# A change to a kernel

A Trainium2 kernel in Tile. Each change is traced through the code before it is run; then its result is given, and at the end why.

## The inputs

From the reference program:

~~~python
D_MODEL = 1024
BATCH = 1
SEQ = 1024
DEPTH = 1
DEC_BATCH = 1
DEC_SEQ = 32
PAST_LEN = 256
CHUNK = 64
GLA_HEADS = 4
GLA_DK = 64
GLA_DV = 128
GLA_LR = 16
GLA_GATE_TAU = 16.0
GDN_HEADS = 4
GDN_DK = 128
GDN_DV = 128
CONV_W = 4
GLA_QK = GLA_HEADS * GLA_DK
GLA_V = GLA_HEADS * GLA_DV
GDN_QK = GDN_HEADS * GDN_DK
GDN_V = GDN_HEADS * GDN_DV
GDN_QKV = 2 * GDN_QK + GDN_V
D_MIX = GLA_V + GDN_V
IN_SIZES = (GLA_QK, GLA_QK, GLA_V, GLA_LR, GLA_V, GDN_QKV, GDN_HEADS, GDN_HEADS, GDN_V)
N_IN = GLA_QK * 2 + GLA_V * 2 + GLA_LR + GDN_QKV + 2 * GDN_HEADS + GDN_V
PEER_HEADS = 8
PEER_QDIM = 256
PEER_HALF = PEER_QDIM // 2
N_KEYS = 128
N_EXPERTS = N_KEYS * N_KEYS
PEER_TOPK = 16
PEER_BLOCK = 256
NORM_EPS = 1e-6
kernel_name = "hymba_gla_gdn_peer_stream_step"
_drawn_inputs = setup_inputs
def setup_inputs(seed: int = 0) -> dict:
    key = jax.random.key(seed)
    ks = jax.random.split(key, 24)
    f32 = jnp.float32
    nrm = lambda k, shape, scale: jax.random.normal(k, shape, f32) * scale
    dt = jnp.exp(jax.random.uniform(ks[12], (DEPTH, GDN_HEADS), f32, math.log(1e-3), math.log(1e-1)))
    return {
        "x_prompt": nrm(ks[0], (BATCH, SEQ, D_MODEL), 1.0),
        "x_sample": nrm(ks[1], (DEC_BATCH, DEC_SEQ, D_MODEL), 1.0),
        "state_gla": nrm(ks[2], (DEPTH, DEC_BATCH, GLA_HEADS, GLA_DK, GLA_DV), 0.1),
        "state_gdn": nrm(ks[3], (DEPTH, DEC_BATCH, GDN_HEADS, GDN_DK, GDN_DV), 0.1),
        "state_gdn_conv": nrm(ks[4], (DEPTH, DEC_BATCH, CONV_W - 1, GDN_QKV), 1.0),
        "norm_mix_w": 1.0 + nrm(ks[5], (DEPTH, D_MODEL), 0.02),
        "w_in": nrm(ks[6], (DEPTH, D_MODEL, N_IN), D_MODEL ** -0.5),
        "gla_w_gk2": nrm(ks[7], (DEPTH, GLA_LR, GLA_QK), GLA_LR ** -0.5),
        "gla_b_gk": nrm(ks[8], (DEPTH, GLA_QK), 0.1),
        "gla_norm_w": 1.0 + nrm(ks[9], (DEPTH, GLA_DV), 0.02),
        "gdn_conv_w": nrm(ks[10], (DEPTH, CONV_W, GDN_QKV), CONV_W ** -0.5),
        "gdn_a_log": jnp.log(jax.random.uniform(ks[11], (DEPTH, GDN_HEADS), f32, 1.0, 16.0)),
        "gdn_dt_bias": jnp.log(jnp.expm1(dt)),
        "gdn_norm_w": 1.0 + nrm(ks[13], (DEPTH, GDN_DV), 0.02),
        "w_out": nrm(ks[14], (DEPTH, D_MIX, D_MODEL), D_MIX ** -0.5),
        "norm_ffn_w": 1.0 + nrm(ks[15], (DEPTH, D_MODEL), 0.02),
        "peer_wq": nrm(ks[16], (DEPTH, D_MODEL, PEER_HEADS * PEER_QDIM), D_MODEL ** -0.5),
        "peer_k1": nrm(ks[17], (DEPTH, PEER_HEADS, N_KEYS, PEER_HALF), PEER_HALF ** -0.5),
        "peer_k2": nrm(ks[18], (DEPTH, PEER_HEADS, N_KEYS, PEER_HALF), PEER_HALF ** -0.5),
        "peer_u": nrm(ks[19], (DEPTH, N_EXPERTS, D_MODEL), D_MODEL ** -0.5),
        "peer_v": nrm(ks[20], (DEPTH, N_EXPERTS, D_MODEL), D_MODEL ** -0.5),
        "norm_final_w": 1.0 + nrm(ks[21], (D_MODEL,), 0.02),
    }
def setup_inputs(seed=0):
    import zlib
    import numpy as np
    out = dict(_drawn_inputs(seed))
    spreads = {}
    factors = {'gla_norm_w': 6.87,
     'gdn_norm_w': 7.304,
     'norm_ffn_w': 8.0,
     'peer_wq': 4.343,
     'peer_k1': 4.385,
     'peer_k2': 4.439,
     'peer_u': 4.698,
     'peer_v': 4.214,
     'norm_final_w': 2.745}
    for name, (base, spread) in spreads.items():
        noise = np.random.default_rng([zlib.crc32(name.encode()), seed]).standard_normal(out[name].shape)
        drawn = base * np.exp(spread * noise) if base else spread * noise
        out[name] = __import__('jax').numpy.asarray(drawn.astype(out[name].dtype))
    for name, factor in factors.items():
        out[name] = (out[name] * factor).astype(out[name].dtype)
    return out
~~~

## The kernel

This version passes the check below. Parts that the changes do not touch are left out, as marked.

~~~python
# ... lines 1 to 4 stand in the diff
from concourse import mybir
from concourse._compat import with_exitstack
from concourse.masks import make_identity
F32 = mybir.dt.float32
F32R = mybir.dt.float32r
I32 = mybir.dt.int32
U32 = mybir.dt.uint32
U8 = mybir.dt.uint8
# ... lines 13 to 17 left out
P = 128
D = 1024
KB = D // P
SEQ = 1024
DEC = 32
NT = SEQ // P
NTOK = SEQ + DEC
TILES = list(range(NT)) + ["S"]
# ... lines 26 to 28 left out
NCAND = 50
LENS = [16, 8, 5, 4, 3, 2, 2, 2]
OFFS = [0, 16, 24, 29, 33, 36, 38, 40, 42, 43, 44, 45, 46, 47, 48, 49]
PROJ = [[0, 1, "S"], [2, 3, 4], [5, 6, 7]]
GROUPS = [[0], [1, "S"], [2, 3], [4, 5], [6, 7]]
# ... lines 34 to 46 stand in the diff
@with_exitstack
def layer_kernel(ctx: ExitStack, tc: tile.TileContext, A: dict):
    nc = tc.nc
    mm = nc.tensor.matmul
    const = ctx.enter_context(tc.tile_pool(name="const", bufs=1))
    dram = ctx.enter_context(tc.tile_pool(name="dram", bufs=1, space=bass.MemoryType.DRAM))
    psum = ctx.enter_context(tc.tile_pool(name="psum", bufs=1, space=bass.MemoryType.PSUM))
    gs = ctx.enter_context(tc.tile_pool(name="gs", bufs=1, side="right"))
    rctx = ExitStack()
    rt = rctx.enter_context(tc.tile_pool(name="rt", bufs=1))
    mctx = ExitStack()
    mc = mctx.enter_context(tc.tile_pool(name="mc", bufs=1))
    mx = mctx.enter_context(tc.tile_pool(name="mx", bufs=1))
    nbank = [0]
    def bank(name, stream=None):
        if stream is None:
            nbank[0] += 1
            stream = ("rt", "gla", "rt", "gla", "gdA", "gdB")[nbank[0] % 6]
        return psum.tile([P, 512], F32, name=name, tag=stream, bufs=1 if stream in ("gdA", "gdB") else 2)
# ... lines 66 to 92 left out
    def ntok(t):
        return DEC if t == "S" else P
    xres, h2d, xdram = {}, {}, {}
    h2Td = dram.tile([P, KB, len(DENSE) * P], F32, name="h2Td")
    where, d_sm, d_qk, d_cv, d_tm = {}, [], [], [], []
    for g, ts in enumerate(PROJ):
        for i, t in enumerate(ts):
            where[t] = g, i
        n = i * P + ntok(t)
        d_sm.append(dram.tile([64, n], F32, name=f"d_sm{g}"))
        d_qk.append(dram.tile([P, 4, n], F32, name=f"d_qk{g}"))
        d_cv.append(dram.tile([P, 12, n], F32, name=f"d_cv{g}"))
        d_tm.append(dram.tile([3, n, 512], F32, name=f"d_tm{g}"))
# ... lines 106 to 119 left out
    def transpose_rows(dst, off, src, n, halves=(0, 1), stream=None):
        for half in halves:
            p = bank("ptr", stream)
            for j in range(4):
                b = (half * 4 + j if len(halves) == 2 else j) * P
                nc.tensor.transpose(p[:, j * P:j * P + n], src[:n, b:b + P],
                                    ident[:n, :n])
            nc.scalar.copy(dst[:, half * 4:half * 4 + 4, off:off + n],
                           p.rearrange("p (j t) -> p j t", j=4)[:, :, :n])
# ... lines 129 to 139 left out
    for g, ts in enumerate(PROJ):
        aA.append(mc.tile([P, len(ts), 4], F32, name=f"aA{g}"))
        egA.append(mc.tile([P, len(ts), 12], F32, name=f"egA{g}"))
        nrA.append(mc.tile([P, len(ts), 20], F32, name=f"nrA{g}"))
# ... lines 144 to 147 left out
    def frame_gates(g, p1, smT, dtb, nexa):
        ni = len(PROJ[g])
        a, eg = aA[g], egA[g]
# ... lines 151 to 154 left out
        for i0, i1, n in pieces(g):
# ... lines 156 to 162 left out
        e = p1.tile(S3, F32, name="ge")
# ... lines 164 to 180 left out
    def frame_norms(g, p1, ss, ib):
        ni = len(PROJ[g])
        nr = nrA[g]
        for i0, i1, n in pieces(g):
# ... lines 185 to 194 left out
    pk = {}
    def project(g):
        tiles = PROJ[g]
        ni = len(tiles)
        N = (ni - 1) * P + ntok(tiles[-1])
        first, last = g == 0, g == len(PROJ) - 1
        sample = tiles[-1] == "S"
# ... lines 202 to 222 left out
        for i, t in enumerate(tiles):
# ... lines 224 to 230 left out
            for half in range(2):
# ... lines 232 to 235 left out
                ks = slice(half * 4, half * 4 + 4)
# ... lines 237 to 247 left out
        def row_tile():
            return p1.tile([P, 3 * P], F32, name="row", bufs=2)
        if first:
            cw = pk["cw"] = p1.tile([P, 12, 4], F32, name="cw")
            nc.scalar.dma_start(cw, A["convw"])
            pk["gw"] = p1.tile([P, 2, P], F32, name="gw")
# ... lines 254 to 256 left out
            pk["hist"] = p1.tile([P, 12, 3], F32, name="hist")
            nc.vector.memset(pk["hist"], 0.0)
            pk["tails"] = p1.tile([P, 12, 3], F32, name="tails")
# ... lines 260 to 274 left out
        for u in range(16):
# ... lines 276 to 285 left out
            ci = p1.tile([P, 3 * P + 3], F32, name="ci", bufs=1)
# ... lines 287 to 299 left out
            if b < 8:
                sq = p1.tile([P, 3 * P], F32, name="sq", bufs=1)
                nc.scalar.activation(sq[:, :L], row[:, :L], AF.Square)
                pn = bank("pn", "rt")
                for i, t in enumerate(tiles):
                    n, o = ntok(t), i * P + (3 if t == "S" else 0)
                    mm(pn[:n, i:i + 1], sq[:, o:o + n], ones[:, 0:1], start=True, stop=True)
                for i0, i1, n in pieces(g):
                    nc.scalar.copy(ss[:n, i0:i1, b], pn[:n, i0:i1])
            if b == 7:
                frame_norms(g, p1, ss, ib)
            nc.scalar.dma_start(d_cv[g][:, b, 0:nf], row[:, 0:nf])
            if sample:
                nc.scalar.dma_start(d_cv[g][:, b, nf:], row[:, nf + 3:L])
            yield None
        for u in range(6):
            c, hf = divmod(u, 2)
            acc = [pbank("ptm") for _ in range((ni + 1) // 2)]
            ps = [acc[i // 2][:, (i % 2) * 256:(i % 2) * 256 + 256] for i in range(ni)]
            for kh in range(4):
                w = chunk(A["win_t"][u, kh])
                for i, t in enumerate(tiles):
                    n = ntok(t)
                    for k in range(2):
                        kb = kh * 2 + k
                        mm3(ps[i][:n], (hh[:, kb, i * P:i * P + n], hl[:, kb, i * P:i * P + n]), (w[0][:, k], w[1][:, k]),
                            kb == 0 and i % 2 == 0, kb == KB - 1, skip_group_check=True)
                yield None
            for i, t in enumerate(tiles):
                n = ntok(t)
                o = p1.tile([P, 256], F32, name="o", bufs=2)
# ... lines 331 to 334 left out
                    o3 = o[:n].rearrange("p (h e) -> p h e", h=2)
                    nc.vector.tensor_tensor(o3, o3, bc(gw[:n, c - 1, None, :], [n, 2, P]), op=ALU.mult)
                nc.scalar.dma_start(d_tm[g][c, i * P:i * P + n, hf * 256:(hf + 1) * 256], o[:n])
            yield None
        if sample:
# ... lines 340 to 365 stand in the diff
            nc.sync.dma_start(xres[t][:ntok(t)], A["xs"] if t == "S" else A["xp"][t * P:(t + 1) * P, :])
        for half in range(8):
            w = rt.tile([P, KB, P], F32, name="wch", tag="wqb", bufs=4)
            nc.sync.dma_start(w, A["wout"][half])
            for t in tiles:
                n = ntok(t)
                p = bank("pwo", "rt")
                for kb in range(KB):
# ... lines 374 to 379 stand in the diff
            nc.scalar.dma_start(xdram[t], xres[t][:n])
    def route(tiles):
        offs = {}
        N = 0
        for t in tiles:
            offs[t] = N
            N += ntok(t)
        h2T = rt.tile([P, KB, N], F32, name="h2T", bufs=1)
        nffn = rt.tile([P, D], F32, name="nffn", tag="wqb", bufs=4)
        nc.scalar.dma_start(nffn, bass.AP(tensor=A["nffn"].tensor, offset=A["nffn"].offset, ap=[[0, P], [1, D]]))
        for t in tiles:
            n = ntok(t)
# ... lines 392 to 394 left out
            transpose_rows(h2T, offs[t], h2, n, stream="rt")
            if t in DENSE:
                i = DENSE.index(t)
# ... lines 398 to 401 left out
        vt = {t: rt.tile([P, 16, 16], F32, name="vt", bufs=2) for t in tiles}
        it = {t: rt.tile([P, 16, 16], U16, name="it", bufs=2) for t in tiles}
        for b in range(16):
            w = rt.tile([P, KB + 1, P], F32, name="wqb", tag="wqb", bufs=4)
            nc.sync.dma_start(w, A["wq"][b])
            p = bank("pq", "rt")
            for kb in range(KB):
                mm(p[:, :N], w[:, kb, :], h2T[:, kb, :], start=(kb == 0), stop=(kb == KB - 1))
            qb = rt.tile([P, N], F32, name="qb", bufs=2)
            nc.scalar.copy(qb, p[:, :N])
            ps = bank("psc", "rt")
            for i, t in enumerate(tiles):
                n = ntok(t)
                mm(ps[:n, i * P:(i + 1) * P], qb[:, offs[t]:offs[t] + n], w[:, KB, :], start=True, stop=True)
            for i, t in enumerate(tiles):
                n = ntok(t)
                sc = rt.tile([P, P], F32, name="sc", bufs=2)
                nc.scalar.copy(sc[:n], ps[:n, i * P:(i + 1) * P])
                sc2 = rt.tile([P, P], F32, name="sc2", bufs=2)
                nc.vector.max(vt[t][:n, b, 0:8], sc[:n])
                nc.vector.max_index(it[t][:n, b, 0:8], vt[t][:n, b, 0:8], sc[:n])
# ... lines 423 to 486 stand in the diff
                mm(pa[h % 2][:n, c * w:(c + 1) * w], kh[r:r + 64, c, :], qh[r:r + 64, c, :], start=True, stop=True)
            for h in range(4):
                src = pa[h % 2][:n, (h // 2) * w:(h // 2 + 1) * w]
                dst, msk = att[:n, h, :], lmu[:n, (lv if lv >= 0 else 7), :n]
                if lv >= 0:
                    src = src.rearrange("p (b x) -> p b x", x=s)
                    dst = dst.rearrange("p (b x) -> p b x", x=2 * s)[:, :, s:]
# ... lines 494 to 509 stand in the diff
               start=True, stop=True)
        for c in range(2):
            nc.vector.scalar_tensor_tensor(S[:, c, :], S[:, c, :], eG[:, c, n - 1:n], pS[:, c * P:(c + 1) * P],
# ... lines 513 to 519 stand in the diff
            mix = mx.tile([P, 512], F32, name="mix")
        ss = mx.tile([P, 4], F32, name="hn_ss" + which, bufs=1)
        junk = mx.tile([P, P], F32, name="hn_junk" + which)
        for h in range(4):
            nc.scalar.activation(junk[:n], o[h], AF.Square, accum_out=ss[:n, h:h + 1])
        if rq is not None:
            nc.vector.tensor_tensor(ss[:n], ss[:n], rq[:n, 4:8], op=ALU.mult)
        nc.scalar.activation(ss[:n], ss[:n], AF.Ln, bias=eps[:n], scale=1.0 / 128)
        nc.scalar.activation(ss[:n], ss[:n], AF.Exp, scale=-0.5)
        if rq is not None:
            nc.vector.tensor_tensor(ss[:n], ss[:n], rq[:n, 0:4], op=ALU.mult)
        for h in range(4):
            nc.vector.scalar_tensor_tensor(mix[:n, h * P:(h + 1) * P], o[h],
# ... lines 533 to 588 stand in the diff
            def upd(x, p, half):
                xv = x[:n].rearrange("p h (b x) -> p (h b) x", x=2 * s)[:, :, half * s:(half + 1) * s]
# ... lines 591 to 597 stand in the diff
                    mm(p3[:n, h * w:(h + 1) * w], XT[:n, h, :], blk(T1[:n, h, :], 0), start=True, stop=True)
            for h in range(4):
                mm(p2[:n, h * w:(h + 1) * w], T1[:n, h, :], blk(XT[:n, h, :], 1), start=True, stop=True)
            if lv < nlv - 1:
# ... lines 602 to 608 stand in the diff
            S = mx.tile([P, 4, P], F32, name="s2_S", tag="w2k", bufs=W2)
            nc.scalar.dma_start(S, A["sgdn"].rearrange("h d e -> d h e"))
# ... lines 611 to 617 stand in the diff
            nc.tensor.transpose(pk[:n, h * P:(h + 1) * P], cv[:, 4 + h, :], ident)
        kt = mx.tile(H4, F32, name="kt", tag="w2k", bufs=W2)
        nc.scalar.copy(kt[:n], pk[:n].rearrange("p (h d) -> p h d", h=4))
        yield None
        pv = bank("pdv", "gdB")
        for h in range(4):
            nc.tensor.transpose(pv[:n, h * P:(h + 1) * P], cv[:, 8 + h, :], ident)
        vy = mx.tile(H4, F32, name="vy", tag="w2k", bufs=W2)
        nc.vector.tensor_tensor(vy[:n], pv[:n].rearrange("p (h d) -> p h d", h=4),
                                bc(nr[:n, 8:12, None], [n, 4, P]), op=ALU.mult)
        yield None
        p = bank("pks", "gdB")
        for h in range(4):
            mm(p[:n, h * P:(h + 1) * P], cv[:, 4 + h, :], S[:, h, :], start=True, stop=True)
        ry = vy
        for h in range(4):
            nc.vector.scalar_tensor_tensor(ry[:n, h, :], p[:n, h * P:(h + 1) * P], eg[:n, h:h + 1], vy[:n, h, :],
                                           op0=ALU.mult, op1=ALU.subtract)
        yield None
        py = bank("py", "gdB")
        for h in range(4):
            mm(py[:n, h * P:(h + 1) * P], XT[:n, h, :], ry[:n, h, :], start=True, stop=True)
        z = mx.tile(H4, F32, name="z", tag="w2k", bufs=W2)
        nc.vector.tensor_tensor(z[:n], py[:n].rearrange("p (h d) -> p h d", h=4), bc(nbr2[:n, :, None], [n, 4, P]),
                                op=ALU.mult)
        zd = mx.tile(H4, F32, name="zd", tag="w2k", bufs=W2)
        nc.vector.tensor_tensor(out=zd[:n], in0=z[:n], in1=bc(eg[:n, 4:8, None], [n, 4, P]), op=ALU.mult)
        yield None
        p = bank("pqs", "gdB")
        for h in range(4):
            mm(p[:n, h * P:(h + 1) * P], cv[:, h, :], S[:, h, :], start=True, stop=True)
        o = mx.tile([P, 512], F32, name="od", tag="w2k", bufs=W2)
        o3 = o.rearrange("p (h d) -> p h d", h=4)
        nc.vector.tensor_tensor(o3[:n], p[:n].rearrange("p (h d) -> p h d", h=4), bc(eg[:n, 0:4, None], [n, 4, P]),
                                op=ALU.mult)
        yield None
        p = bank("pqz", "gdB")
        for h in range(4):
            mm(p[:n, h * P:(h + 1) * P], QK[:n, h, :], z[:n, h, :], start=True, stop=True)
        nc.vector.tensor_tensor(o[:n], o[:n], p[:n], op=ALU.add)
        yield None
        p = bank("pds", "gdB")
        for h in range(4):
            mm(p[:, h * P:(h + 1) * P], kt[:n, h, :], zd[:n, h, :], start=True, stop=True)
        for h in range(4):
            nc.vector.scalar_tensor_tensor(S[:, h, :], S[:, h, :], eg[:, 8 + h:9 + h], p[:, h * P:(h + 1) * P],
                                           op0=ALU.mult, op1=ALU.add)
        yield None
        if t == "S":
            nc.scalar.dma_start(A["o_gdn_s"].rearrange("h d e -> d h e"), S)
        head_norm(n, [o[:n, h * P:(h + 1) * P] for h in range(4)], nr, g2, o)
        yield None
        transpose_rows(mixT[t], 0, o, n, halves=[1], stream="gdB")
    def select(t, vt, it):
        n = ntok(t)
# ... lines 673 to 696 left out
        i1 = rt.tile([P, 8, 16], U16, name="i1", bufs=4)
        nc.scalar.copy(i1[:n], bc(i4[:n, :, 0, 0:1], S3))
        base = rt.tile([P, 8, 16], F32, name="base")
        nc.vector.memset(base, 0.0)
        for q in range(1, 16):
            nc.vector.copy_predicated(i1[:n], M4[:n, q - 1], bc(i4[:n, :, 0, q:q + 1], S3))
# ... lines 703 to 714 left out
        i2 = rt.tile([P, 8, 16], U16, name="i2", bufs=4)
        nc.scalar.copy(i2[:n], T[:n, :, :, 0])
        gate = (rt if t in DENSE else gs).tile([P, P], F32, name="gate", bufs=4 if t in DENSE else 5)
        g3 = gate.rearrange("p (h k) -> p h k", h=8)
        nc.vector.tensor_tensor(g3[:n], sc[:n], bc(sc[:n, :, 0:1], [n, 8, 16]), op=ALU.subtract)
        nc.scalar.activation(gate[:n], gate[:n], AF.Exp)
        gsum = rt.tile([P, 8], F32, name="gsum")
        nc.vector.tensor_reduce(out=gsum[:n], in_=g3[:n], axis=AX.X, op=ALU.add)
        nc.vector.reciprocal(gsum[:n], gsum[:n])
# ... lines 724 to 730 stand in the diff
        nc.scalar.copy(ff[:, 1, :], i2)
        p = bank("pgt", "gla")
        nc.tensor.transpose(p[:, 0:P], ff[:, 0, :], ident)
        nc.tensor.transpose(p[:, P:2 * P], ff[:, 1, :], ident)
        nc.tensor.transpose(p[:, 2 * P:3 * P], gate, ident)
        fw = gx.tile([P, 3, P], F32, name="gmf")
        nc.scalar.copy(fw, p[:, :3 * P].rearrange("p (a t) -> p a t", a=3))
        f1, f2, gT = [fw[:, i, :] for i in range(3)]
        neg = gx.tile([P, 2, P], F32, name="neg")
        nf1, ngT = neg[:, 0, :], neg[:, 1, :]
        nc.scalar.mul(nf1, f1, -1.0)
        nc.scalar.mul(ngT, gT, -1.0)
        for ch in range(P // GT):
            st = gx.tile([P, P, GT], F32, name="gst", bufs=2)
            for q in range(GT // 4):
                t0 = ch * GT + q * 4
                Aq = gx.tile([P, 4, P], F32, name="gA", tag="gab", bufs=4)
                Bq = gx.tile([P, 4, P], F32, name="gB", tag="gab", bufs=4)
                nc.vector.tensor_tensor(Bq, bc(iota128[:, None, :], [P, 4, P]), bc(f2[:, t0:t0 + 4, None], [P, 4, P]),
                                        op=ALU.is_equal)
                if GA[q % 4] == "a":
                    for j in range(4):
                        c = slice(t0 + j, t0 + j + 1)
                        nc.scalar.activation(Aq[:, j, :], iota128, AF.Abs, bias=nf1[:, c])
                        nc.scalar.activation(Aq[:, j, :], Aq[:, j, :], AF.Relu, scale=ngT[:, c], bias=gT[:, c])
                elif GA[q % 4] == "d":
                    for j in range(4):
                        nc.vector.tensor_scalar(Aq[:, j, :], iota128, f1[:, t0 + j:t0 + j + 1],
                                                gT[:, t0 + j:t0 + j + 1], op0=ALU.is_equal, op1=ALU.mult)
                else:
                    nc.vector.tensor_tensor(Aq, bc(iota128[:, None, :], [P, 4, P]),
                                            bc(f1[:, t0:t0 + 4, None], [P, 4, P]), op=ALU.is_equal)
                    for j in range(4):
                        nc.scalar.activation(Aq[:, j, :], Aq[:, j, :], AF.Copy, scale=gT[:, t0 + j:t0 + j + 1])
                pm = bank("pgm", ("gla", "gdA", "gla", "gdB")[q % 4])
                for j in range(4):
# ... lines 767 to 772 stand in the diff
        hl = dn.tile([P, KB, M], F32R, name="hl")
        hh = dn.tile([P, KB, M], F32R, name="hh")
        hp = []
        for kb in range(KB):
            hx = dn.tile([P, M], F32, name="hx", tag="w", bufs=2)
            nc.sync.dma_start(hx, h2Td[:, kb, :])
            hp.append(split(hh[:, kb, :], hl[:, kb, :], hx))
        return hp
    def dense(hp):
        M = len(DENSE) * P
        acc = []
        for t in DENSE:
            a = dv.tile([P, D], F32, name=f"acc{t}")
            nc.scalar.dma_start(a, xdram[t])
            acc.append(a)
        vrows = A["v"].rearrange("(a b) d -> b a d", b=P)
        for j in range(P // CB):
            G = dv.tile([P, len(DENSE), P // GT, CB, GT], F32, name="G", bufs=2)
            nc.sync.dma_start(G, gd[:, j].rearrange("p t c (b f) -> p t c b f", b=CB))
            ws, vs = [], []
            for b in range(CB):
                blk = j * CB + b
                ux = dv.tile([P, KB, P], F32, name="ux", tag="vx", bufs=4)
                nc.sync.dma_start(ux, A["ut"][blk])
                uh = dv.tile([P, KB, P], F32R, name="uh", bufs=2)
                ul = dv.tile([P, KB, P], F32R, name="ul", bufs=2)
                u = split(uh, ul, ux)
                pD = bank("pD", "rt")
                for kb in range(KB):
                    mm3(pD[:, :M], (u[0][:, kb, :], u[1][:, kb, :]), hp[kb], kb == 0, kb == KB - 1)
# ... lines 803 to 805 left out
                nc.vector.tensor_tensor(w3, w3, G[:, :, :, b, :].rearrange("p t c f -> p (t c) f"), op=ALU.mult)
                wh = dv.tile([P, M], F32R, name="wh", bufs=CB)
                wl = dv.tile([P, M], F32R, name="wl", bufs=CB)
                ws.append(split(wh, wl, w))
# ... lines 810 to 813 left out
                vs.append(split(vh, vl, vx))
            for ti in range(len(DENSE)):
                for half in range(2):
                    p = bank("pV", ("gla", ("gdA", "gdB")[ti % 2])[half])
# ... lines 818 to 835 left out
    def prepare_rows(t, i1, i2, gate):
# ... lines 837 to 842 left out
        if t == "S":
# ... lines 844 to 851 left out
            gate = gs.tile([P, 32], F32, name="gateS")
# ... lines 853 to 859 left out
    def u_phase(t, ei, eiT, gate):
# ... lines 861 to 882 left out
        with tc.high_priority():
            nc.scalar.activation(act[:, :ns], act[:, :ns], AF.Gelu_apprx_tanh)
            nc.vector.tensor_tensor(act[:, :ns], act[:, :ns], gate[:, :ns], op=ALU.mult)
            pw = bank("pw", "pv")
# ... lines 887 to 895 left out
    def v_phase(t):
        eiT, wT = ready[t]
        nr = ntok(t) // 4
        pv = [bank("pv0", "pv"), bank("pv1", "pv")]
        W4 = wT[:, :4 * nr].rearrange("p (c r) -> p c r", c=4)
        for r in range(nr):
            wd = gp.tile([P, 4, 32], F32, name="wd", bufs=3)
# ... lines 903 to 905 left out
            for c in range(4):
                tok = c * nr + r
                g = gp.tile([P, D], F32, name="vg", bufs=VB)
                nc.gpsimd.indirect_dma_start(out=g, out_offset=None, in_=A["v"],
                                             in_offset=idx_of(eiT[:, tok:tok + 1]))
                vs.append(g)
                yield None
            for half in range(2):
                for c in range(4):
                    mm(pv[half][c * 32:(c + 1) * 32, :], wd[:, c, :],
                       vs[c][:, half * 512:(half + 1) * 512], start=(r == 0), stop=(r == nr - 1),
                       tile_position=(0, c * 32), skip_group_check=True)
        x = gp.tile([P, D], F32, name="xf", tag="vg", bufs=VB)
        if t == "S":
            nc.gpsimd.memset(x, 0.0)
            for c in range(4):
                nc.sync.dma_start(x[c * 32:c * 32 + nr], xdram[t][c * nr:(c + 1) * nr, :])
# ... lines 923 to 927 left out
        nf = gp.tile([P, D], F32, name="nf", tag="vg", bufs=VB)
        load_nfin(nf)
        final_norm(x, gp, nf)
        if t == "S":
            for c in range(4):
                nc.scalar.dma_start(A["ys"][c * nr:(c + 1) * nr, :], x[c * 32:c * 32 + nr])
        else:
            nc.scalar.dma_start(A["yp"][t * P:(t + 1) * P, :], x)
    def urgent(gen):
        while True:
            with tc.high_priority():
# ... lines 939 to 948 stand in the diff
        gens = [g for g in gens if g is not None]
        while gens:
            for g in list(gens):
# ... lines 952 to 961 stand in the diff
    lmw = mc.tile([P, P], F32, name="lmw", tag="eps2")
    lmu = mc.tile([P, 8, P], U8, name="lmu")
    nc.gpsimd.memset(lmt, 1.0)
    for i in range(7):
# ... lines 966 to 985 left out
    S1, S2 = {}, {}
    S1["P"] = mc.tile([P, 2, P], F32, name="s1_P")
    S2["P"] = mc.tile([P, 4, P], F32, name="s2_P")
    nc.gpsimd.memset(S1["P"], 0.0)
# ... lines 990 to 1035 stand in the diff
    dense(hp)
    prev = None
    for t in [t for g in GROUPS for t in g if t not in DENSE]:
        weave(urgent(v_phase(prev)) if prev is not None else None, u_phase(t, *sel[t]))
        prev = t
    weave(urgent(v_phase(prev)))
OUTS = dict(yp=(SEQ, D), ys=(DEC, D), o_gla_p=(4, 64, 128), o_gdn_p=(4, 128, 128), o_conv_p=(128, 12, 3),
            o_gla_s=(4, 64, 128), o_gdn_s=(4, 128, 128), o_conv_s=(128, 12, 3))
def prepare(x_prompt, x_sample, state_gla, state_gdn, state_gdn_conv, norm_mix_w, w_in, gla_w_gk2, gla_b_gk,
            gla_norm_w, gdn_conv_w, gdn_a_log, gdn_dt_bias, gdn_norm_w, w_out, norm_ffn_w, peer_wq, peer_k1,
            peer_k2, peer_u, peer_v, norm_final_w):
    w = np.asarray(w_in)[0]
    edges = np.cumsum([0, 256, 256, 512, 16, 512, 1536, 4, 4, 512])
    gq, gk, gv, glr, gg, dqkv, da, db, dz = [w[:, a:b] for a, b in zip(edges[:-1], edges[1:])]
    def rows(m):
        return m.reshape(KB, P, m.shape[1]).transpose(1, 0, 2)
    wc = np.concatenate([gq, gk, dqkv, gv, gg, dz], 1)
    wsm = np.zeros((D, P), w.dtype)
    wsm[:, 0:16], wsm[:, 36:40], wsm[:, 40:44] = glr, da, db
    def parts(m, k):
        return rows(m).reshape(P, KB // k, k, m.shape[1]).transpose(1, 0, 2, 3)
    win_c = np.stack([parts(wc[:, i:i + P], 4) for i in range(0, 2048, P)])
    win_t = np.stack([parts(wc[:, i:i + 256], 2) for i in range(2048, 3584, 256)])
    wo = np.asarray(w_out)[0]
    wqm = np.asarray(peer_wq)[0]
    k1, k2 = np.asarray(peer_k1)[0], np.asarray(peer_k2)[0]
    k12 = np.stack([k1, k2], 1).reshape(16, P, P).transpose(2, 0, 1)
    return dict(
        xp=np.asarray(x_prompt)[0], xs=np.asarray(x_sample)[0],
        sgla=np.asarray(state_gla)[0, 0], sgdn=np.asarray(state_gdn)[0, 0],
        sconv=np.asarray(state_gdn_conv)[0, 0].reshape(3, 12, P).transpose(2, 1, 0),
        nmix=np.asarray(norm_mix_w), nffn=np.asarray(norm_ffn_w), nfin=np.asarray(norm_final_w)[None],
        win_c=win_c, win_t=win_t, win_s=parts(wsm, 4),
        gk2=np.asarray(gla_w_gk2)[0], bgk=np.asarray(gla_b_gk), glanw=np.asarray(gla_norm_w),
        gdnnw=np.asarray(gdn_norm_w), convw=np.asarray(gdn_conv_w)[0].reshape(4, 12, P).transpose(2, 1, 0),
        alog=np.asarray(gdn_a_log), dtb=np.asarray(gdn_dt_bias),
        wout=np.stack([rows(wo[:, i:i + P]) for i in range(0, D, P)]),
        wq=np.stack([np.concatenate([rows(wqm[:, b * P:(b + 1) * P]), k12[:, b:b + 1]], 1) for b in range(16)]),
        ut=np.asarray(peer_u)[0].reshape(P, P, KB, P).transpose(1, 3, 2, 0),
        u=np.asarray(peer_u)[0], v=np.asarray(peer_v)[0])
def kernel(**inputs):
    import concourse.bacc as bacc
    from concourse.bass_utils import run_bass_kernel_spmd
    nc = bacc.Bacc("TRN2", target_bir_lowering=False, num_devices=1)
    arrays, A = {}, {}
    for name, a in prepare(**inputs).items():
        a = np.ascontiguousarray(a)
        arrays[name] = a
        A[name] = nc.dram_tensor(name, a.shape, mybir.dt.from_np(a.dtype), kind="ExternalInput").ap()
    for name, shape in OUTS.items():
        A[name] = nc.dram_tensor(name, shape, F32, kind="ExternalOutput").ap()
# ... lines 1087 to 1093 left out
~~~

## The check

Each version is built for the chip and then run in the instruction-level simulator with its race detector on. The run must end, and the outputs must be finite and agree with the reference within bounds. A version can fail by a data race, a semaphore race, a deadlock, NaN or inf, wrong values, a read of memory that it has not written, or a refusal by the build. The simulator fills memory that was never written with NaN and refuses most reads of bytes that still belong to an earlier tile. Tile gives a tile its slot at its first write; tiles of one tag take their slots in the order in which the code first writes them, while other ready work may be reordered; a deadlock over slots is found when the kernel is built.

## Change 1, to the kernel above

~~~diff
--- before.py
+++ after.py
@@ -1,4 +1,5 @@
 from contextlib import ExitStack
+from itertools import chain
 import numpy as np
 import concourse.bass as bass
 import concourse.tile as tile
@@ -34,13 +35,17 @@
 DENSE = [2, 3, 4, 5]
 CB = 4
 GA = "xxax"
+SB = {"s_w2k_128": 9, "s_w1k_256": 4, "s_w1k_64": 6, "s_qh": 2}
+COMING = {1: [0, 1], 2: [2, 3, 4]}
+CP = 2
+BGN = [0, 0, 13, 13, 13, 13, 13, 13, 13]
+GMN = 2
 WB = 2
 WS = 0
 UB = 3
 VB = 5
 W2 = 11
 TM = 4
-STEPS_ = [[13, 13, None], [13, 13, None]]
 GT = 32
 def bc(ap, shape):
     return ap.to_broadcast(shape)
@@ -340,26 +345,29 @@
             nc.scalar.dma_start(A["o_conv_s"], tails)
         if last:
             nc.scalar.dma_start(A["o_conv_p"], hist)
-    def mixers(t, prev, *others):
-        parts = list(others) + ([gdn_state(prev)] if prev is not None else [])
-        if t is not None:
-            n = ntok(t)
-            g, c0 = where[t][0], where[t][1] * P
-            sml = mx.tile([64, n], F32, name="sml", bufs=2)
-            nc.sync.dma_start(sml, d_sm[g][:, c0:c0 + n])
-            nc.vector.memset(sml[32:33], 1.0)
-            qk = mx.tile([P, 4, n], F32, name="qk", bufs=2)
-            nc.sync.dma_start(qk, d_qk[g][:, :, c0:c0 + n])
-            cv = mx.tile([P, 12, n], F32, name="cv", bufs=2)
-            nc.sync.dma_start(cv, d_cv[g][:, :, c0:c0 + n])
-            tm = []
-            for c in range(3):
-                x = mx.tile([P, 512], F32, name=f"tm{c}", tag="tm", bufs=TM)
-                nc.sync.dma_start(x[:n], d_tm[g][c, c0:c0 + n, :])
-                tm.append(x)
-            mixT[t] = rt.tile([P, KB, n], F32, name="mixT", bufs=3)
-            parts += [gdn_free(t, cv, tm[2]), gla(t, qk, sml[:33], tm[0], tm[1])]
-        weave(*parts)
+    def inputs(t):
+        n = ntok(t)
+        g, c0 = where[t][0], where[t][1] * P
+        sml = mtile(t, [64, n], "sml", bufs=2)
+        nc.sync.dma_start(sml, d_sm[g][:, c0:c0 + n])
+        nc.vector.memset(sml[32:33], 1.0)
+        qk = mtile(t, [P, 4, n], "qk", bufs=2)
+        nc.sync.dma_start(qk, d_qk[g][:, :, c0:c0 + n])
+        cv = mtile(t, [P, 12, n], "cv", bufs=2)
+        nc.sync.dma_start(cv, d_cv[g][:, :, c0:c0 + n])
+        mixT[t] = rt.tile([P, KB, n], F32, name="mixT", tag="mixS" if t == "S" else "mixT", bufs=1 if t == "S" else 3)
+        return gdn_free(t, cv), gla(t, qk, sml[:33])
+    def by_token(t, c):
+        n = ntok(t)
+        g, c0 = where[t][0], where[t][1] * P
+        x = mx.tile([P, 512], F32, name=f"tm{c}", tag="tm", bufs=TM)
+        nc.sync.dma_start(x[:n], d_tm[g][c, c0:c0 + n, :])
+        return x
+    def mtile(t, shape, name, tag=None, bufs=1):
+        if t != "S":
+            return mx.tile(shape, F32, name=name, tag=tag or name, bufs=bufs)
+        tag = "s_" + (f"{tag}_{int(np.prod(shape[1:]))}" if tag in ("w1k", "w2k") else name)
+        return sp.tile(shape, F32, name=name, tag=tag, bufs=SB.get(tag, 1))
     def out_proj(tiles):
         for t in tiles:
             xres[t] = rt.tile([P, D], F32, name="xr", bufs=2)
@@ -374,6 +382,7 @@
                     mm(p[:n, :P], mixT[t][:, kb, :], w[:, kb, :], start=(kb == 0), stop=(kb == KB - 1))
                 xs = xres[t][:n, half * P:(half + 1) * P]
                 nc.vector.tensor_tensor(xs, xs, p[:n, :P], op=ALU.add)
+            yield None
         for t in tiles:
             n = ntok(t)
             xdram[t] = dram.tile([n, D], F32, name=f"xd_{t}")
@@ -423,64 +432,71 @@
                 nc.vector.match_replace(sc2[:n], vt[t][:n, b, 0:8], sc[:n], NEG)
                 nc.vector.max(vt[t][:n, b, 8:16], sc2[:n])
                 nc.vector.max_index(it[t][:n, b, 8:16], vt[t][:n, b, 8:16], sc2[:n])
+            yield None
         for t in tiles:
             sel[t] = select(t, vt[t], it[t])
-    def gla(t, qk, glrT, gv, g1):
+            yield None
+    def routing(tiles):
+        yield from out_proj(tiles)
+        yield from route(tiles)
+    def gla(t, qk, glrT):
         n = ntok(t)
+        st = "rt" if t == "S" else "gla"
+        gv, g1 = by_token(t, 0), by_token(t, 1)
         if t == "S":
-            S = mx.tile([P, 2, P], F32, name="s1_S", tag="w1k", bufs=8)
+            S = mtile(t, [P, 2, P], "s1_S", tag="w1k", bufs=8)
             nc.scalar.dma_start(S, A["sgla"].rearrange("(c two) d e -> (two d) c e", two=2))
         else:
             S = S1["P"]
-        px = bank("pgx", "gla")
+        px = bank("pgx", st)
         mm(px[:n, :256], glrT, gk2, start=True, stop=True)
-        xg = mx.tile([P, 256], F32, name="xg", tag="w1k", bufs=8)
+        xg = mtile(t, [P, 256], "xg", tag="w1k", bufs=8)
         nc.scalar.copy(xg[:n], px[:n, :256])
-        la = mx.tile([P, 256], F32, name="la", tag="w1k", bufs=8)
+        la = mtile(t, [P, 256], "la", tag="w1k", bufs=8)
         nc.vector.scalar_tensor_tensor(la[:n], xg[:n], -1.0, xg[:n], op0=ALU.mult, op1=ALU.min)
         nc.scalar.activation(la[:n], la[:n], AF.Exp)
         nc.scalar.activation(la[:n], la[:n], AF.Ln, bias=ones[:n, 0:1])
         nc.vector.scalar_tensor_tensor(la[:n], xg[:n], 0.0, la[:n], op0=ALU.min, op1=ALU.subtract)
-        pg = bank("pgc", "gla")
+        pg = bank("pgc", st)
         for c in range(2):
             mm(pg[:, c * n:(c + 1) * n], la[:n, c * P:(c + 1) * P], tri[:n, :n], start=True, stop=True)
-        G = mx.tile([P, 2, n], F32, name="G", tag="w1k", bufs=8)
+        G = mtile(t, [P, 2, n], "G", tag="w1k", bufs=8)
         nc.scalar.activation(G, pg[:, :2 * n].rearrange("p (c t) -> p c t", c=2), AF.Copy, scale=1.0 / 16.0)
-        eG = mx.tile([P, 2, n], F32, name="eG", tag="w1k", bufs=8)
+        eG = mtile(t, [P, 2, n], "eG", tag="w1k", bufs=8)
         nc.scalar.activation(eG, G, AF.Exp)
-        qe = mx.tile([P, 2, n], F32, name="qe", tag="w1k", bufs=8)
+        qe = mtile(t, [P, 2, n], "qe", tag="w1k", bufs=8)
         nc.vector.tensor_tensor(qe, qk[:, 0:2], eG, op=ALU.mult)
-        pr = bank("pgr", "gla")
+        pr = bank("pgr", st)
         mm(pr[:n, :256], stc[:n, :n], la[:n], start=True, stop=True)
-        kd = mx.tile([P, 256], F32, name="kd", tag="w1k", bufs=8)
+        kd = mtile(t, [P, 256], "kd", tag="w1k", bufs=8)
         nc.scalar.activation(kd[:n], pr[:n, :256], AF.Exp, scale=1.0 / 16.0)
-        pk = bank("pgk", "gla")
+        pk = bank("pgk", st)
         for c in range(2):
             nc.tensor.transpose(pk[:n, c * P:(c + 1) * P], qk[:, 2 + c, :], ident)
         nc.vector.tensor_tensor(kd[:n], kd[:n], pk[:n, :256], op=ALU.mult)
         yield None
-        att = mx.tile([P, 4, n], F32, name="att", tag="att", bufs=1)
+        att = mtile(t, [P, 4, n], "att", tag="att", bufs=1)
         nc.vector.memset(att, 0.0)
         for lv in range(-1, n.bit_length() - 1):
             if lv < 0:
                 qh, kh = qk[:, 0:2], qk[:, 2:4]
             else:
                 s = 1 << lv
-                E = mx.tile([P, 2, n], F32, name="E", tag="w1k", bufs=8)
+                E = mtile(t, [P, 2, n], "E", tag="w1k", bufs=8)
                 G4 = G.rearrange("p c (b x) -> p c b x", x=2 * s)
                 E4 = E.rearrange("p c (b x) -> p c b x", x=2 * s)
                 ref = bc(G4[:, :, :, s - 1:s], [P, 2, n // (2 * s), s])
                 nc.vector.tensor_tensor(E4[:, :, :, 0:s], ref, G4[:, :, :, 0:s], op=ALU.subtract)
                 nc.vector.tensor_tensor(E4[:, :, :, s:], G4[:, :, :, s:], ref, op=ALU.subtract)
                 nc.scalar.activation(E, E, AF.Exp)
-                qh = mx.tile([P, 2, n // 2], F32, name="qh", bufs=2)
-                kh = mx.tile([P, 2, n], F32, name="kh", tag="w1k", bufs=8)
+                qh = mtile(t, [P, 2, n // 2], "qh", bufs=2)
+                kh = mtile(t, [P, 2, n], "kh", tag="w1k", bufs=8)
                 for c in range(2):
                     nc.vector.tensor_tensor(out=qh[:, c].rearrange("p (b x) -> p b x", x=s),
                                             in0=qk[:, c].rearrange("p (b x) -> p b x", x=2 * s)[:, :, s:],
                                             in1=E4[:, c, :, s:], op=ALU.mult)
                 nc.vector.tensor_tensor(kh, qk[:, 2:4], E, op=ALU.mult)
-            pa = [bank("pga0", "gla"), bank("pga1", "gla")]
+            pa = [bank("pga0", st), bank("pga1", st)]
             w = n if lv < 0 else n // 2
             for h in range(4):
                 c, r = h // 2, (h % 2) * 64
@@ -494,16 +510,16 @@
                     msk = msk.rearrange("p (b x) -> p b x", x=2 * s)[:, :, s:]
                 nc.vector.copy_predicated(dst, msk, src)
             yield None
-        po = [bank("pgo0", "gla"), bank("pgo1", "gla")]
+        po = [bank("pgo0", st), bank("pgo1", st)]
         oh = [po[h % 2][:n, (h // 2) * P:(h // 2 + 1) * P] for h in range(4)]
         for h in range(4):
             c, r = h // 2, (h % 2) * 64
             mm(oh[h], qe[r:r + 64, c, :], S[r:r + 64, c, :], start=True, stop=False)
             mm(oh[h], att[:n, h, :], gv[:n, h * P:(h + 1) * P], start=False, stop=True)
         yield None
-        mix = head_norm(n, oh, None, g1)
-        yield None
-        pS = bank("pgs", "gla")
+        mix = head_norm(n, oh, None, g1, sp.tile([P, 512], F32, name="s_mix") if t == "S" else None)
+        yield None
+        pS = bank("pgs", st)
         for h in range(4):
             c, r = h // 2, (h % 2) * 64
             mm(pS[r:r + 64, c * P:(c + 1) * P], kd[:n, h * 64:(h + 1) * 64], gv[:n, h * P:(h + 1) * P],
@@ -513,7 +529,7 @@
                                            op0=ALU.mult, op1=ALU.add)
         if t == "S":
             nc.scalar.dma_start(A["o_gla_s"].rearrange("(c two) d e -> (two d) c e", two=2), S)
-        transpose_rows(mixT[t], 0, mix, n, halves=[0], stream="gla")
+        transpose_rows(mixT[t], 0, mix, n, halves=[0], stream=st)
     def head_norm(n, o, rq, gate, mix=None):
         which = "A" if rq is None else "B"
         if mix is None:
@@ -533,56 +549,57 @@
                                            ss[:n, h:h + 1], gate[:n, h * P:(h + 1) * P],
                                            op0=ALU.mult, op1=ALU.mult)
         return mix
-    def gdn_free(t, cv, g2):
+    def gdn_free(t, cv):
         n = ntok(t)
+        st = "rt" if t == "S" else "gdA"
         g, i = where[t]
         nr, eg, a, br2 = nrA[g][:, i, :], egA[g][:, i, :], aA[g][:, i, :], nrA[g][:, i, 12:16]
-        am = mx.tile([P, 4, n], F32, name="am", tag="w2k", bufs=W2)
+        am = mtile(t, [P, 4, n], "am", tag="w2k", bufs=W2)
         for h in range(4):
             nc.scalar.activation(am[:n, h, :], stc[:n, :n], AF.Copy, scale=a[:n, h:h + 1])
-        pd = bank("pdd", "gdA")
+        pd = bank("pdd", st)
         for h in range(4):
             mm(pd[:n, h * n:(h + 1) * n], am[:n, h, :], tri[:n, :n], start=True, stop=True)
-        dec = mx.tile([P, 4, n], F32, name="dec", tag="w2k", bufs=W2)
+        dec = mtile(t, [P, 4, n], "dec", tag="w2k", bufs=W2)
         nc.scalar.activation(dec[:n], pd[:n, :4 * n].rearrange("p (h t) -> p h t", h=4), AF.Exp)
         nc.vector.tensor_tensor(out=dec[:n], in0=dec[:n], in1=bc(tri[:n, None, :n], [n, 4, n]), op=ALU.mult)
         yield None
-        pc = bank("pdc", "gdA")
+        pc = bank("pdc", st)
         for h in range(4):
             mm(pc[:n, h * n:(h + 1) * n], cv[:, 4 + h, :], cv[:, 4 + h, :], start=True, stop=True)
         yield None
-        LT = mx.tile([P, 4, n], F32, name="LT", tag="w2k", bufs=W2)
+        LT = mtile(t, [P, 4, n], "LT", tag="w2k", bufs=W2)
         for h in range(4):
             nc.vector.scalar_tensor_tensor(LT[:n, h, :], pc[:n, h * n:(h + 1) * n], br2[:n, h:h + 1],
                                            dec[:n, h, :], op0=ALU.mult, op1=ALU.mult)
         yield None
-        pq = bank("pdq", "gdA")
+        pq = bank("pdq", st)
         for h in range(4):
             mm(pq[:n, h * n:(h + 1) * n], cv[:, 4 + h, :], cv[:, h, :], start=True, stop=True)
-        QK = mx.tile([P, 4, n], F32, name="QK", tag="w2k", bufs=W2)
+        QK = mtile(t, [P, 4, n], "QK", tag="w2k", bufs=W2)
         nc.vector.tensor_tensor(QK[:n], pq[:n, :4 * n].rearrange("p (h t) -> p h t", h=4), dec[:n], op=ALU.mult)
         def v3(p):
             return p[:n, :4 * n].rearrange("p (h t) -> p h t", h=4)
-        X = mx.tile([P, 4, n], F32, name="X", tag="w2k", bufs=W2)
-        XT = mx.tile([P, 4, n], F32, name="XT", tag="w2k", bufs=W2)
+        X = mtile(t, [P, 4, n], "X", tag="w2k", bufs=W2)
+        XT = mtile(t, [P, 4, n], "XT", tag="w2k", bufs=W2)
         idb = bc(ident[:n, None, :n], [n, 4, n])
         nlv = n.bit_length() - 1
         for lv in range(nlv):
             if lv == 0:
-                ML = mx.tile([P, 4, n], F32, name="ML", tag="w2k", bufs=W2)
+                ML = mtile(t, [P, 4, n], "ML", tag="w2k", bufs=W2)
                 nc.vector.tensor_tensor(ML[:n], LT[:n], bc(lm0[:n, None, :n], [n, 4, n]), op=ALU.mult)
                 nc.vector.tensor_tensor(XT[:n], idb, ML[:n], op=ALU.subtract)
-                p = bank("pi0", "gdA")
+                p = bank("pi0", st)
                 for h in range(4):
                     nc.tensor.transpose(p[:n, h * n:(h + 1) * n], ML[:n, h, :], ident[:n, :n])
                 nc.vector.tensor_tensor(X[:n], idb, v3(p), op=ALU.subtract)
                 yield None
                 continue
             s = 1 << lv
-            p1 = bank("pi1", "gdA")
+            p1 = bank("pi1", st)
             for h in range(4):
                 mm(p1[:n, h * n:(h + 1) * n], LT[:n, h, :], X[:n, h, :], start=True, stop=True)
-            T1 = mx.tile([P, 4, n], F32, name="T1", tag="w2k", bufs=W2)
+            T1 = mtile(t, [P, 4, n], "T1", tag="w2k", bufs=W2)
             nc.vector.tensor_tensor(T1[:n], v3(p1), bc(lmt[:n, lv, None, :n], [n, 4, n]), op=ALU.mult)
             def blk(x, half):
                 return x.rearrange("p (b x) -> p b x", x=2 * s)[:, :, half * s:(half + 1) * s]
@@ -591,7 +608,7 @@
                 nc.vector.tensor_tensor(xv, xv, p[:n, :2 * n].rearrange("p (c x) -> p c x", x=s), op=ALU.subtract)
             yield None
             w = n // 2
-            p23 = bank("pi2", "gdA")
+            p23 = bank("pi2", st)
             p3, p2 = p23[:, :2 * n], p23[:, 2 * n:4 * n]
             if lv < nlv - 1:
                 for h in range(4):
@@ -602,7 +619,7 @@
                 upd(X, p3, 0)
             upd(XT, p2, 1)
             yield None
-        gdn_pending[t] = cv, nr, eg, XT, QK, g2
+        gdn_pending[t] = cv, nr, eg, XT, QK
     def gdn_state(t):
         n = ntok(t)
         if t == "S":
@@ -611,7 +628,8 @@
         else:
             S = S2["P"]
         H4 = [P, 4, P]
-        cv, nr, eg, XT, QK, g2 = gdn_pending.pop(t)
+        cv, nr, eg, XT, QK = gdn_pending.pop(t)
+        g2 = by_token(t, 2)
         nbr2 = nr[:, 16:20]
         pk = bank("pdk", "gdB")
         for h in range(4):
@@ -724,7 +742,8 @@
         nc.vector.tensor_tensor(g3[:n], g3[:n], bc(gsum[:n, :, None], [n, 8, 16]), op=ALU.mult)
         i1, i2 = [x.rearrange("p h k -> p (h k)") for x in (i1, i2)]
         return (i1, i2, gate) if t in DENSE else prepare_rows(t, i1, i2, gate)
-    def gate_matrix(t, i1, i2, gate):
+    def gate_matrix(t):
+        i1, i2, gate = sel[t]
         ti = DENSE.index(t)
         ff = gx.tile([P, 2, P], F32, name="ff")
         nc.scalar.copy(ff[:, 0, :], i1)
@@ -767,6 +786,7 @@
                     mm(pm[:, j * P:(j + 1) * P], Aq[:, j, :], Bq[:, j, :], start=True, stop=True)
                 nc.scalar.copy(st[:, :, q * 4:q * 4 + 4].rearrange("p i t -> p t i"),
                                pm.rearrange("p (t i) -> p t i", t=4))
+                yield None
             nc.sync.dma_start(gd[:, :, ti, ch, :], st.rearrange("p (g c) t -> p g (c t)", c=CB))
     def dense_in():
         M = len(DENSE) * P
@@ -939,10 +959,11 @@
                 if next(gen, 0) == 0:
                     return
             yield None
-    def some(gen, n):
+    def some(gen, n, pace=1):
         while n is None or n > 0:
-            if next(gen, 0) == 0:
-                return
+            for _ in range(pace):
+                if next(gen, 0) == 0:
+                    return
             n = n and n - 1
             yield None
     def weave(*gens):
@@ -952,10 +973,10 @@
                 if next(g, 0) == 0:
                     gens.remove(g)
     ready = {}
-    STEPS = [list(x) for x in STEPS_]
     p1ctx = ExitStack()
     p1 = p1ctx.enter_context(tc.tile_pool(name="p1", bufs=1))
-    ge = ctx.enter_context(tc.tile_pool(name="ge", bufs=1, side="right"))
+    spctx = ExitStack()
+    sp = spctx.enter_context(tc.tile_pool(name="sp", bufs=1, side="right"))
     weave(project(0))
     lmt = mc.tile([P, 7, P], BF16, name="lmt")
     lm0 = mc.tile([P, P], F32, name="lm0")
@@ -990,46 +1011,44 @@
     nc.gpsimd.memset(S2["P"], 0.0)
     sel, mixT = {}, {}
     gdn_pending = {}
-    waiting = []
-    order = [(t, g) for g in GROUPS for t in g]
-    prev = None
-    coming = None
-    for k, (t, g) in enumerate(order + [(None, None)]):
-        if coming is None and len(STEPS) > 0:
-            coming, steps = project(len(PROJ) - len(STEPS)), list(STEPS.pop(0))
-        if coming is not None:
-            c = steps.pop(0)
-            mixers(t, prev[0] if prev else None, some(coming, c))
-            if not steps:
-                coming = None
-                if not STEPS:
-                    p1ctx.close()
-                    gp = ctx.enter_context(tc.tile_pool(name="gp", bufs=1, side="right", reuse_waits="tile"))
-        else:
-            mixers(t, prev[0] if prev else None)
-        if prev is not None and prev[0] == prev[1][-1]:
-            for f in waiting:
-                route(f)
-            waiting = []
-            if prev[1] is GROUPS[0]:
-                with tc.high_priority():
-                    out_proj(prev[1])
-                    route(prev[1])
-            else:
-                out_proj(prev[1])
-                waiting.append(prev[1])
-        prev = (t, g)
+    behind = iter(())
+    coming = {k: project(g) for g, ks in COMING.items() for k in ks[:1]}
+    for g, ks in COMING.items():
+        for k in ks[1:]:
+            coming[k] = coming[ks[0]]
+    for k in range(NT + 1):
+        parts = [some(behind, BGN[k])]
+        if k in coming:
+            last = coming[k] is not coming.get(k + 1)
+            parts.append(some(coming[k], None if last else 13, 1 if not last else CP))
+        if k:
+            parts.append(gdn_state(k - 1) if k != 2 else chain(gdn_state(1), gdn_state("S")))
+        if k == 0:
+            free_s, gla_s = inputs("S")
+        if k < NT:
+            parts += inputs(k)
+        if k < 2:
+            parts.append((free_s, gla_s)[k])
+        weave(*parts)
+        if k == 2:
+            spctx.close()
+            ge = ctx.enter_context(tc.tile_pool(name="ge", bufs=1, side="right", reuse_waits="tile"))
+        if k in coming and last and k + 1 not in coming:
+            p1ctx.close()
+            gp = ctx.enter_context(tc.tile_pool(name="gp", bufs=1, side="right", reuse_waits="tile"))
+        for g in GROUPS:
+            if k and max(t for t in g if t != "S") == k - 1:
+                if g is GROUPS[0]:
+                    with tc.high_priority():
+                        weave(routing(g))
+                else:
+                    behind = chain(behind, routing(g))
     nc.scalar.dma_start(A["o_gla_p"].rearrange("(c two) d e -> (two d) c e", two=2), S1["P"])
     nc.scalar.dma_start(A["o_gdn_p"].rearrange("h d e -> d h e"), S2["P"])
     mctx.close()
     gx = rctx.enter_context(tc.tile_pool(name="gx", bufs=1, reuse_waits="tile"))
     dn = ctx.enter_context(tc.tile_pool(name="dn", bufs=1, side="right", reuse_waits="tile"))
-    for t in DENSE[:2]:
-        gate_matrix(t, *sel[t])
-    for f in waiting:
-        route(f)
-    for t in DENSE[2:]:
-        gate_matrix(t, *sel[t])
+    weave(some(chain(*(gate_matrix(t) for t in DENSE)), None, GMN), some(behind, None))
     hp = dense_in()
     rctx.close()
     dv = ctx.enter_context(tc.tile_pool(name="dv", bufs=1, reuse_waits="tile"))
~~~

### Trace

1. Hunks in order.
- Import of `chain`. New constants `SB`, `COMING`, `CP`, `BGN`, `GMN`; `STEPS_` is gone.
- `mixers` becomes `inputs`, `by_token` (tag `tm`, `TM = 4`) and `mtile` (S tiles go to pool `sp`). mixT is split into tags `mixT` (3) and `mixS` (1).
- `out_proj` and `route` become generators, joined by `routing`.
- `gla` and `gdn_free` use PSUM tag `rt` for S. `gdn_state` fetches g2 itself.
- `gate_matrix` yields; `some` gains `pace`.
- `sp` opens before `project(0)`; `ge` opens after k = 2.
- The main loop has 9 trips, with a tail weave of gate matrices and routing.

2. Does each projection end before its readers? `coming` is {0,1: project(1); 2,3,4: project(2)}. At k=0, `last` is False, giving 13 steps. At k=1, `coming[1] is not coming.get(2)` is True, so n is None with pace 2 and the generator runs out. Tile 2 (group 1) is read at k=2. At k=4, `coming.get(5)` is None, so project(2) finishes before tile 5 at k=5. `n and n-1` keeps None and counts 13 down to 0. `last` is stale for k≥5, but `k in coming` guards it. `p1ctx.close()` runs only at k=4, since 2 is in `coming` at k=1.

3. S path. k=0 creates both generators and weaves `free_s`; k=1 weaves `gla_s`; k=2 chains `gdn_state(1)` and `gdn_state("S")`. `gdn_pending["S"]` is set at k=0 and popped at k=2. The last reader of `sp` (cv, QK, XT of S) lies in that weave, and `spctx.close()` follows it. The right stack is gs, sp, then gs, ge, gp, dn: last opened, first closed.

4. Do the `sp` slots suffice? `[P,4,32]` gives `s_w2k_128`, 9 slots. `gdn_free` keeps at most LT, QK, X, XT, T1 plus one short-lived tile. `s_w1k_256` (4) holds exactly s1_S, xg, la, kd. `s_w1k_64` (6) holds G, eG, qe, E, kh, five live. `s_qh` has 2; att, sml, qk, cv and s_mix have 1 each, for one tile each. About 15 KiB in all. ge's size is left out, so no total can be formed; ge no longer coexists with sp.

5. Tag `tm` at k=1. First writes in round 1 are g2(0), gv(1), g1(1), gv(S), g1(S): five tiles on four slots. Is that a deadlock? g1(S) waits for g2(0), last read by `head_norm` in segment 8 of `gdn_state(0)`. g1(S) is first needed in `head_norm` of `gla("S")`: one yield, then levels -1..4 (six yields), then po in segment 8 and the norm in segment 9. Segment 8 of `gdn_state(0)` stands earlier in the code and, with the segments before it, uses gdB, w2k and the `B` tags, none of which needs g1(S). So the wait resolves. At k=2, g2(1), gv(2), g1(2) and later g2(S) are four at most.

6. PSUM tag `rt`, 2 slots. po of S holds both across a yield. The next `rt` bank waits for `head_norm` of S. That norm needs s_mix, hn_ssA and hn_junkA, whose next user, `gla(1)`, norms in segment 11, and g1(S), whose wait goes back to code before po. No edge leads to the waiting bank. In reverse, a project accumulator, if it held one `rt` slot, would delay po[1], but would finish on its own weight chunks with its banks already taken; whether one does is not shown, since pbank's text is left out. In `gdn_free("S")`, pc alone crosses a yield, holding one slot.

7. w2k (11) at k=2. `gdn_free(2)` holds LT, QK, X, XT, T1: 5. The S state holds s2_S, kt, z, zd, od after vy is dead: 5. The pending XT and QK of tile 1 are read before S starts. Ten fit.

8. mixT, 3 slots. Reads come in `out_proj`, steps 1 to 8 of `behind`; the first write is in the last segment of gla, round 12 (1+8+1+1 yields before it). k=3: tiles 1, 2, 3. k=4: 2, 3, 4. k=5: tile 5 needs a slot; `out_proj([2,3])` occupies rounds 1 to 8, before round 12. k=7: tile 7 wants a slot of 4, 5, 6; `out_proj([4,5])` ends in round 8. `BGN` gives 13 steps, above 8. mixS has a single user.

9. Does `behind` finish in time? A two-tile group takes 8+16+2 = 26 yields. [1,S] is added after k=2 and ends at k=4; [2,3] is added after k=4 and ends at k=6; [4,5] is added after k=6 and ends at k=8. So `sel[2..5]` exist before the tail. [6,7] is drained by `some(behind, None)`. Each group is added only once its last `gdn_state` is done, so mixT is fully written.

10. Tail: i1 and i2 have 4 slots, full with tiles 2 to 5. `select(6)` is step 25 of behind; by then gate_matrix has had 50 steps at 32 per tile. `ff` of tile 2 was read at step 1 and of tile 3 at step 33. Two slots are freed for 6 and 7, earlier in code. The dense `gate` tiles are not extended, since 6 and 7 use gs. `rt` banks serve routing; `gla`, `gdA` and `gdB` serve gate_matrix, whose banks do not cross a yield.

11. cv, qk and sml have 2 slots: cv(k-1) is read by `gdn_state(k-1)` beside cv(k), and `inputs(k+1)` comes after that weave. g2 is read from `d_tm`, written by the finished projection; the DRAM tile carries the order. `x[:n]` covers every later read.

12. `ge` is bound only after k=2, while `select(0)` calls `prepare_rows` after k=1. Does `prepare_rows` use ge? Its lines are left out; the printed part uses gs, and `u_phase` is called only at the end. Nothing printed shows a use of ge that early.

13. Weighing: no printed line fails. The riskiest new accesses are the fifth `tm` tile at k=1, closed by g2(0)'s last read standing in segment 8 before the S norm, and mixT at k=5 and 7, closed by `out_proj` ending at round 8. What remains is the unseen use of ge, the space total and pbank. The forecast is a pass.

Verdict before the run: it passes the check (chance of passing: 77 in 100).

### Result

The version passed the check.

## Why change 1 passed

A near version deadlocked:

~~~text
DeadlockException: Deadlock detected!
Tile base_8898 (needed by I-8899, InstMemset from kernel.py::715) is waiting for a slot of tag 'base' (without tag= or offset=, a tile's tag is its name) of pool 'rt' (bufs=1); all of that tag's slots are held by base_5131.
Tile tm1_1905 (needed by I-1906, InstDMACopy from kernel.py::361) is waiting for a slot of tag 'tm' of pool 'mx' (bufs=4); all of that tag's slots are held by tm0_1889, tm0_1903, tm1_1891, tm2_1893.
Tile x_5207 (needed by I-5208, InstDMACopy from kernel.py::215) is waiting for a slot of tag 'xr' of pool 'rt' (bufs=2); all of that tag's slots are held by x_5203, xr_4571.
[cut]
~~~

From that version to this one:

~~~diff
--- before.py
+++ after.py
@@ -356,11 +356,12 @@
         cv = mtile(t, [P, 12, n], "cv", bufs=2)
         nc.sync.dma_start(cv, d_cv[g][:, :, c0:c0 + n])
-        tm = []
-        for c in range(3):
-            x = mx.tile([P, 512], F32, name=f"tm{c}", tag="tm", bufs=TM)
-            nc.sync.dma_start(x[:n], d_tm[g][c, c0:c0 + n, :])
-            tm.append(x)
         mixT[t] = rt.tile([P, KB, n], F32, name="mixT", tag="mixS" if t == "S" else "mixT", bufs=1 if t == "S" else 3)
-        return gdn_free(t, cv, tm[2]), gla(t, qk, sml[:33], tm[0], tm[1])
+        return gdn_free(t, cv), gla(t, qk, sml[:33])
+    def by_token(t, c):
+        n = ntok(t)
+        g, c0 = where[t][0], where[t][1] * P
+        x = mx.tile([P, 512], F32, name=f"tm{c}", tag="tm", bufs=TM)
+        nc.sync.dma_start(x[:n], d_tm[g][c, c0:c0 + n, :])
+        return x
     def mtile(t, shape, name, tag=None, bufs=1):
         if t != "S":
@@ -439,7 +440,8 @@
         yield from out_proj(tiles)
         yield from route(tiles)
-    def gla(t, qk, glrT, gv, g1):
+    def gla(t, qk, glrT):
         n = ntok(t)
         st = "rt" if t == "S" else "gla"
+        gv, g1 = by_token(t, 0), by_token(t, 1)
         if t == "S":
             S = mtile(t, [P, 2, P], "s1_S", tag="w1k", bufs=8)
@@ -548,5 +550,5 @@
                                            op0=ALU.mult, op1=ALU.mult)
         return mix
-    def gdn_free(t, cv, g2):
+    def gdn_free(t, cv):
         n = ntok(t)
         st = "rt" if t == "S" else "gdA"
@@ -618,5 +620,5 @@
             upd(XT, p2, 1)
             yield None
-        gdn_pending[t] = cv, nr, eg, XT, QK, g2
+        gdn_pending[t] = cv, nr, eg, XT, QK
     def gdn_state(t):
         n = ntok(t)
@@ -627,5 +629,6 @@
             S = S2["P"]
         H4 = [P, 4, P]
-        cv, nr, eg, XT, QK, g2 = gdn_pending.pop(t)
+        cv, nr, eg, XT, QK = gdn_pending.pop(t)
+        g2 = by_token(t, 2)
         nbr2 = nr[:, 16:20]
         pk = bank("pdk", "gdB")
~~~

The tightest place is tag `tm`, four slots (`TM = 4`). In the near version `inputs("S")` and then `inputs(0)` each write three `tm` tiles at k=0: six for four slots. The message shows `tm1_1905` waiting while `tm0_1889`, `tm1_1891`, `tm2_1893` and `tm0_1903` hold all four. These are likely S's three tiles and tile 0's gv, so the waiter is tile 0's g1. S's gv and g1 are read only by `gla_s` at k=1, and its g2 only by `gdn_state("S")` at k=2. The S norm shares `hn_ssA` with `gla(0)`, whose norm needs the waiting g1. That likely closes the cycle; the `base` and `xr` waits are likely downstream.

The passing version writes them at use: `gv, g1 = by_token(t, 0), by_token(t, 1)` inside `gla`, and `g2 = by_token(t, 2)` inside `gdn_state`. At k=0 only two exist. At k=1 there are five, but the fifth, g1(S), waits for g2(0), last read in segment 8 of `gdn_state(0)`, which does not need it. At k=2 there are four.

The deciding rule is that a slot is taken at first write, in code order within a tag. It comes from the stated check; the message confirms the shortage.

On a chip. No chip run of this version is shown, and a pass in the simulator leaves that open.

The trace in hindsight. Step 5 decided it: it counted five first writes on four slots and found that g2(0)'s last reader does not depend on g1(S). Recounted: segment 8 of `gdn_state(0)`, segment 9 for the S norm, round 12 for the mixT write, 26 steps per two-tile group and 32 yields per gate matrix all hold. Step 12 (use of `ge` in `prepare_rows`), step 6 (`pbank`) and step 4 (size of `ge`, space total) rested on left-out lines; the build and the simulator pass settle them for the check. The trace named no second fault.

To carry over. When a tile's work is split across later trips of a woven loop, count the first writes per tag in code order, and check that each waiting tile's slot is freed by a reader that does not depend on that waiting tile. Loads made when a generator is built, ahead of its first step, hold slots until its last reader.
